# Hybrid layer step: modulated projections, window attention, pooled mixing, residual layer norm

A Trainium2 kernel in raw Bass, and a series of changes to it. Each change is traced through the code, then its result is given.

The kernel normalises nine 128-token tiles of `x_all`, transposes them into `xnT`, modulates them with shift and scale vectors computed from `cT`, and splits the result into `h_hi` and `h_lo`. TensorE walks the list `UNITS`: projection, pooling (`z`) and gate-row (`r`) products go into three rotating banks of `proj_ps`, which ScalarE or VectorE frees through `act_free` and `dve_free`. GpSimd computes the low halves of weights and the windowed sums in `sA` and `sB`, while the attention steps of `SLOTS` are interleaved with the units. The output stage multiplies the mixed tiles by `w_out`, adds the scaled residual and applies a layer norm in `yr`. Semaphores order all the engines and DMAs, and several SBUF regions are shared by tensors with different lifetimes.

## The inputs

The reference program's inputs, by name, type and shape:

~~~text
x_prompt: float32 [1, 1024, 1024]
x_sample: float32 [8, 16, 1024]
cache_k: float32 [1, 8, 128, 2, 64]
cache_v: float32 [1, 8, 128, 2, 64]
state_pool: float32 [1, 8, 15, 512]
c_prompt: float32 [1, 1024]
c_sample: float32 [8, 1024]
w_ada: float32 [1, 1024, 3072]
b_ada: float32 [1, 3072]
w_in: float32 [1, 1024, 2304]
attn_sinks: float32 [1, 8]
w_pool: float32 [1, 4, 128, 128]
pool_scale: float32 [1, 512]
w_out: float32 [1, 1024, 1024]
ln_g: float32 [1, 1024]
ln_b: float32 [1, 1024]
~~~

## The kernel

This version passes the check below. Parts that the changes do not touch are left out, as marked.

~~~python
import concourse.bass as bass
from concourse import mybir
import numpy as np
F32 = mybir.dt.float32
F32R = mybir.dt.float32r
ALU = mybir.AluOpType
ACT = mybir.ActivationFunctionType
AX = mybir.AxisListType
P = 128
D = 1024
SEQ = 1024
NSEQ = 8
LS = 16
TOK = SEQ + NSEQ * LS
KT = D // P
TILES = TOK // P
NCH = 3
CW = TOK // NCH
PW2 = SEQ - 2 * CW
HD = 64
QB = 64
NQ = 16
WIN = 128
HIST = 15
NSP = NSEQ // 2
NSTEP = NQ + NSP
ALPHA = float(2.0 ** 0.25)
EPS = 1e-5
SCALE = HD ** -0.5
UE = HIST + SEQ
UW = UE + NSEQ * (HIST + LS)
UB = (UW + 7) // 8 * 8
ADA = [0, 2, 1, 3, 4, 5]
K_BLK, V_BLK = 0, 1
GA_BLK = [2, 3, 4, 5]
Q_BLK = [6, 7, 8, 9]
GROUPS = [3, 2, 1, 0]
U_BLK = [10 + 2 * GROUPS.index(g) for g in range(4)]
GP_BLK = [11 + 2 * GROUPS.index(g) for g in range(4)]
NBLK = 18
RAW = 4
XS = 6
KVS = 4
def unit_list():
    units = []
    for c in range(NCH):
        units += [("k", 0, c), ("v", 0, c)]
    units += [("ga", j, c) for j in range(4) for c in range(NCH)]
    units += [("q", j, c) for j in range(4) for c in range(NCH)]
    for s, g in enumerate(GROUPS):
        for c in range(NCH):
            units.append(("u", g, c))
            if s and c == 0:
                units += [("z", GROUPS[s - 1], i) for i in range(NCH)]
        units += [("gp", g, c) for c in range(NCH - 1)]
        if s == 3:
            units += [("r", row, half) for row in range(2) for half in range(2)]
        units.append(("gp", g, NCH - 1))
    units += [("z", GROUPS[3], c) for c in range(NCH)]
    return units
UNITS = unit_list()
NU = len(UNITS)
BLOCK_OF = {"k": [K_BLK], "v": [V_BLK], "ga": GA_BLK, "q": Q_BLK, "u": U_BLK, "gp": GP_BLK}
def block_of(n):
    kind, j, _ = UNITS[n]
    return BLOCK_OF[kind][j] if kind in BLOCK_OF else None
LAST_UNIT = {block_of(n): n for n in range(NU) if block_of(n) is not None}
FIRST_UNIT = {block_of(n): n for n in reversed(range(NU)) if block_of(n) is not None}
LAST_PROJ = max(LAST_UNIT.values())
FREED_BY_ACT = ("v", "u", "r")
def freed_count(n):
    act = UNITS[n][0] in FREED_BY_ACT
    return act, sum((UNITS[m][0] in FREED_BY_ACT) == act for m in range(n + 1))
def count(kinds, n):
    return sum(UNITS[m][0] in kinds for m in range(n + 1))
def unit_index(kind, j, c):
    return UNITS.index((kind, j, c))
GATES = [n for n in range(NU) if UNITS[n][0] in ("ga", "gp")]
PLACES = [n for n in range(28, LAST_PROJ) if block_of(n) is not None] + [NU + m for m in range(2 * TILES)]
SLOTS = {PLACES[(5 * s) // 4]: [s] for s in range(NSTEP + 2)}
def keys_of(i):
    if i >= NQ:
        return WIN, LS
    nk = min(i + 1, 3) * QB
    return min(nk, WIN), max(nk - WIN, 0)
def seconds(i):
    return sum(keys_of(s)[1] > 0 for s in range(i + 1))
def hybrid_step(nc, x_all, cT_d, bT_d, w_ada, w_in, w_out, w_pool, pscale_d, sinkp_d, sinks_d, kcT, vc, kc_tail, vc_tail,
                histT, ln_g, ln_b, ident_d, sel_d, ebc_d, brow_d, cos_d, sin_d,
                y_out, kT_out, vT_out, upT_out, usT_out, kcT_out, vc_out):
    top = [nc.sbuf_base + 31 & ~31]
    def place(name, shape, dt=F32, at=None):
        size = 4
        for s in shape[1:]:
            size *= s
        if at is None:
            at = top[0]
            top[0] = (at + size + 31) & ~31
        return nc.alloc_sbuf_tensor_at(name, shape, dt, offset=at)
    def region(size):
        at = top[0]
        top[0] = (at + size + 31) & ~31
        return at
    r_h = region(2 * KT * TOK * 4)
    h_hi = place("h_hi", [P, KT, TOK], F32R, at=r_h)
    h_lo = place("h_lo", [P, KT, TOK], F32R, at=r_h + KT * TOK * 4)
    wo_hi = place("wo_hi", [P, KT, D], F32R, at=r_h)
    wo_lo = place("wo_lo", [P, KT, D], F32R, at=r_h + KT * TOK * 4)
    r_mx = region(KT * TOK * 4)
    xnT = place("xnT", [P, KT, TOK], at=r_mx)
    mixed = place("mixed", [P, KT, TOK], at=r_mx)
    r_q = region(4 * TOK * 4)
    qP = place("qP", [P, NQ, 4, QB], at=r_q)
    qS = place("qS", [P, NSEQ, 4, LS], at=r_q + NQ * 4 * QB * 4)
    xs = place("xs", [P, XS, D], at=r_q)
    wada_late = place("wada_late", [P, KT, 512], at=r_q)
    wada = [place(f"wada{i}", [P, KT, 512], at=r_h + o * TOK * 4) for i, o in enumerate((0, KT, KT // 2, KT + KT // 2))]
    r_a = top[0]
    Vc = place("Vc", [P, NQ, P])
    r_p = top[0]
    assert r_q + XS * D * 4 <= r_p
# ... lines 122 to 126 left out
    kT = place("kT", [P, TOK])
    th = place("th", [P, 2, CW])
    Ks = place("Ks", [P, KVS, 2, WIN])
    Vs = place("Vs", [P, KVS, 2, P])
    r_u = region(3 * UB * 4)
    rt1 = place("rt1", [P, 2, CW], at=r_u)
    rt2 = place("rt2", [P, 2, CW], at=r_u + 2 * CW * 4)
    cosT = place("cosT", [P, TOK], at=r_u + 4 * CW * 4)
    sinT = place("sinT", [P, TOK], at=r_u + 4 * CW * 4 + TOK * 4)
    assert 4 * CW * 4 + 2 * TOK * 4 <= 3 * UB * 4
    uext = place("uext", [P, UW], at=r_u)
    sA = place("sA", [P, UW], at=r_u + UB * 4)
    sB = place("sB", [P, UW], at=r_u + 2 * UB * 4)
    gateB = place("gateB", [P, 2, D], at=r_u)
    w_raw = place("w_raw", [P, RAW, KT, P])
# ... lines 142 to 152 left out
    m_lo = place("m_lo", [P, 2, KT, P], F32R, at=r_hl + 2 * KT * P * 4)
    part = place("part", [P, 2, 512])
    wp = place("wp", [P, 4, P])
    vnew = place("vnew", [LS, NSEQ, P])
# ... lines 157 to 187 left out
    proj_ps = nc.alloc_psum_tensor("proj_ps", [P, 3, 512], F32)
    s_ps = nc.alloc_psum_tensor("s_ps", [P, 2, 512], F32)
    t_ps = nc.alloc_psum_tensor("t_ps", [P, 2, 512], F32)
    o_ps = nc.alloc_psum_tensor("o_ps", [P, 512], F32)
    sem = nc.alloc_semaphore
    ld_c = sem("ld_c"); ld_id = sem("ld_id"); ld_small = sem("ld_small"); ld_cs = sem("ld_cs"); ld_brow = sem("ld_brow")
    ld_ada = [sem(f"ld_ada{i}") for i in range(4)]
    ld_late = sem("ld_late")
    ld_x = [sem(f"ld_x{i}") for i in range(XS)]
# ... lines 197 to 213 left out
    def cols(c):
        return slice(CW * c, CW * (c + 1))
    block = nc.Block()
    with block as block:
        @block.sync
        def _(sp):
            sp.dma_start(cT[:], cT_d).then_inc(ld_c, 16)
            def load_ada(a):
                sp.dma_start(wada[a][:], w_ada[ADA[a]]).then_inc(ld_ada[a], 16)
            def load_x(t):
                if t >= XS:
                    sp.wait_ge(xt_done, 2 * (t - XS + 1))
                sp.dma_start(xs[:, t % XS, :], x_all[t]).then_inc(ld_x[t % XS], 16)
            def load_w(b):
                if b >= RAW:
                    sp.wait_ge(whi_done, b - RAW + 1)
                    sp.wait_ge(wlo_done, b - RAW + 1)
                sp.dma_start(w_raw[:, b % RAW], w_in[b]).then_inc(ld_w[b % RAW], 16)
            def load_w_out(k):
                b = NBLK + k
                sp.wait_ge(whi_done, b - RAW + 1)
                if k < RAW:
                    sp.wait_ge(wlo_done, b - RAW + 1)
                elif k % 2 == 0:
                    sp.wait_ge(wlo_v, (k - RAW) // 2 + 1)
                else:
                    sp.wait_ge(wlo_done, NBLK + (k - RAW) // 2 + 1)
                sp.dma_start(wo_raw[:, b % RAW], w_out[k]).then_inc(ld_w[b % RAW], 16)
            def load_kv(p):
                pair = slice(2 * p, 2 * p + 2)
                sp.dma_start(Ks[:, p], kcT[pair].rearrange("s p t -> p s t")).then_inc(ld_kv[p], 16)
                sp.dma_start(Vs[:, p], vc[pair].rearrange("s p d -> p s d")).then_inc(ld_kv[p], 16)
            def samples_u():
                return uext[:, UE:UW].rearrange("p (s t) -> p s t", t=HIST + LS)
            def load_history(s):
                if s == 0:
                    sp.wait_ge(rope_done, 15)
                else:
                    sp.wait_ge(d_done, s)
                    sp.wait_ge(st_u, 32 * s)
                sp.dma_start(samples_u()[:, :, 0:HIST], histT[GROUPS[s]]).then_inc(ld_hist, 16)
            def store_u(s):
                g = GROUPS[s]
                sp.wait_ge(act_free, freed_count(unit_index("u", g, NCH - 1))[1])
                sp.dma_start(upT_out[g], uext[:, UE - HIST:UE]).then_inc(st_u, 16)
                sp.dma_start(usT_out[g], samples_u()[:, :, LS:HIST + LS]).then_inc(st_u, 16)
            load_ada(0)
            load_x(0)
            sp.dma_start(ident[:], ident_d).then_inc(ld_id, 16)
            sp.dma_start(sel[:], sel_d).then_inc(ld_id, 16)
            sp.dma_start(bT[:], bT_d).then_inc(ld_id, 16)
            load_x(1)
            load_x(2)
            load_ada(1)
            load_w(0)
            load_w(1)
            load_ada(2)
            load_ada(3)
            load_x(3)
            load_x(4)
            load_x(5)
            sp.dma_start(cosT[:], cos_d).then_inc(ld_cs, 16)
            sp.dma_start(sinT[:], sin_d).then_inc(ld_cs, 16)
            load_x(6)
            load_x(7)
            load_x(8)
            load_w(2)
            sp.dma_start(ebc[:], ebc_d).then_inc(ld_small, 16)
            sp.dma_start(wp[:], w_pool).then_inc(ld_small, 16)
            sp.dma_start(psc[:], pscale_d).then_inc(ld_small, 16)
            sp.dma_start(skp[:], sinkp_d).then_inc(ld_small, 16)
            sp.dma_start(sks[:], sinks_d).then_inc(ld_small, 16)
            load_w(3)
            sp.wait_ge(xt_done, 2 * TILES)
            sp.dma_start(wada_late[:], w_ada[ADA[4]]).then_inc(ld_late, 16)
            load_w(4)
            sp.wait_ge(ada_done, 5)
            sp.dma_start(wada_late[:], w_ada[ADA[5]]).then_inc(ld_late, 16)
            load_w(5)
            sp.wait_ge(ada_evac, 6)
            sp.dma_start(part[9:10, :, :], brow_d).then_inc(ld_brow, 16)
            load_w(6)
            load_w(7)
            load_w(8)
            sp.wait_ge(rope_done, NCH)
            sp.dma_start(kT_out, kT[:, SEQ - WIN:TOK]).then_inc(st_k, 16)
            sp.wait_ge(act_free, NCH)
            sp.dma_start(vT_out, vT[:, SEQ - WIN:TOK]).then_inc(st_v, 16)
            sp.dma_start(kcT_out, kc_tail).then_inc(st_misc, 16)
            sp.dma_start(vc_out, vc_tail).then_inc(st_misc, 16)
            load_w(9)
            load_w(10)
# ... lines 306 to 326 left out
            for k in range(RAW, KT):
                load_w_out(k)
            sp.wait_ge(unit_done, LAST_PROJ + 1)
            sp.dma_start(lnG[:], ln_g.to_broadcast([P, D])).then_inc(ld_ln, 16)
            sp.dma_start(lnB[:], ln_b.to_broadcast([P, D])).then_inc(ld_ln, 16)
            sp.wait_ge(whi_done, NBLK + KT)
            sp.wait_ge(wlo_v, KT // 2)
            sp.wait_ge(wlo_done, NBLK + KT // 2)
            for t in range(TILES):
                if t >= 2:
                    sp.wait_ge(r_done, 2 * (t - 1))
                sp.dma_start(xf[:, t % 2, :], x_all[t]).then_inc(ld_xf[t % 2], 16)
                if t >= 1:
                    sp.wait_ge(yb_done, t)
                    sp.dma_start(y_out[t - 1], yr[:, (t - 1) % 2, :]).then_inc(st_y[(t - 1) % 2], 16)
            last = TILES - 1
            for half in range(2):
                w = slice(512 * half, 512 * (half + 1))
                sp.wait_ge(yb_done, TILES + half)
                sp.dma_start(y_out[last][:, w], yr[:, last % 2, w]).then_inc(st_y[last % 2], 16)
            sp.wait_ge(st_y[0], 16 * (TILES // 2 + 2))
            sp.wait_ge(st_y[1], 16 * (TILES // 2))
            sp.wait_ge(st_k, 16)
            sp.wait_ge(st_v, 16)
            sp.wait_ge(st_u, 32 * 4)
            sp.wait_ge(st_misc, 16 * 2)
        @block.tensor
        def _(pe):
            def ada(a):
                if a < 4:
                    w = wada[a]
                    pe.wait_ge(ld_ada[a], 16)
                else:
                    w = wada_late
                    pe.wait_ge(ld_late, 16 * (a - 3))
                if a == 0:
                    pe.wait_ge(c_done, 1)
                if a >= 2:
                    pe.wait_ge(ada_evac, a - 1)
                for k in range(KT):
                    g = 32 * (k % 4)
                    mm = pe.matmul(s_ps[g:g + 32, a % 2, :], cpad[:, k, :], w[:, k, :], start=(k < 4), stop=(k >= 4), tile_position=(0, g))
                mm.then_inc(ada_done, 1)
            def select(a):
                pe.wait_ge(ada_evac, a + 1)
                if a:
                    pe.wait_ge(mod_done, a)
                for m in range(4):
                    mm = pe.matmul(o_ps[:, 9 * m:9 * m + 9], part[:, a % 2, P * m:P * (m + 1)], sel[:], start=True, stop=True)
                mm.then_inc(sel_done, 1)
            def x_transpose(t):
                pe.wait_ge(xn_done, t + 1)
                if t == 0:
                    pe.wait_ge(ld_id, 48)
                for h in range(2):
                    if t:
                        pe.wait_ge(xte_a if h else xte_v, t)
                    for k in range(4):
                        mm = pe.transpose(t_ps[:, h, P * k:P * (k + 1)], xs[:, t % XS, P * (4 * h + k):P * (4 * h + k + 1)], ident[:])
                    mm.then_inc(xt_done, 1)
            def wait_bank(n):
                if n >= 3:
                    act, v = freed_count(n - 3)
                    pe.wait_ge(act_free if act else dve_free, v)
            def unit(n, slices=range(KT)):
# ... lines 392 to 395 left out
                if kind == "z":
                    pe.wait_ge(d_done, GROUPS.index(j) + 1)
                    pe.wait_ge(ld_small, 80)
                    dd = sB if j % 2 == 0 else sA
                    mm = pe.matmul(bank[:, 0:CW], wp[:, j, :], dd[:, cols(c)], start=True, stop=True)
                elif kind == "r":
                    pe.wait_ge(ld_brow, 16)
                    mm = pe.matmul(bank[:], ebc[:, j, :], part[:, c, :], start=True, stop=True)
                else:
                    b = block_of(n)
                    w = b % 2
                    if n == FIRST_UNIT[b] and slices[0] == 0:
                        pe.wait_ge(whi_done, b + 1)
                        pe.wait_ge(wlo_done, b + 1)
                    if kind == "k":
                        for k in slices:
                            if k % 2 == 0:
                                pe.wait_ge(hhi_done, 4 * c + k // 2 + 1)
                            pe.matmul(bank[:, 0:CW], w_hi[:, w, k, :], h_hi[:, k, cols(c)], start=(k == 0), stop=False)
                            pe.matmul(bank[:, 0:CW], w_lo[:, w, k, :], h_hi[:, k, cols(c)], start=False, stop=False)
                        for k in slices:
                            if k % 2 == 0:
                                g = 4 * c + k // 2
                                pe.wait_ge(hlo_p if g % 2 else hlo_v, g // 2 + 1)
                            mm = pe.matmul(bank[:, 0:CW], w_hi[:, w, k, :], h_lo[:, k, cols(c)], start=False, stop=(k == KT - 1))
                    else:
                        for k in slices:
                            hi, lo = h_hi[:, k, cols(c)], h_lo[:, k, cols(c)]
                            pe.matmul(bank[:, 0:CW], w_hi[:, w, k, :], hi, start=(k == 0), stop=False)
                            pe.matmul(bank[:, 0:CW], w_hi[:, w, k, :], lo, start=False, stop=False)
                            mm = pe.matmul(bank[:, 0:CW], w_lo[:, w, k, :], hi, start=False, stop=(k == KT - 1))
                if slices[-1] == KT - 1:
                    mm.then_inc(unit_done, 1)
            def v_transposes(m):
                pe.wait_ge(vte_done, m - 1) if m >= 2 else pe.wait_ge(xte_a if m else xte_v, TILES)
                if m == 0:
                    pe.wait_ge(act_free, NCH)
                for i in range(4):
                    if m < 4:
                        c = 4 * m + i
                        w = P if c < NQ - 1 else QB
                        mm = pe.transpose(t_ps[0:w, m % 2, P * i:P * (i + 1)], vT[:, QB * c:QB * c + w], ident[:])
                    else:
# ... lines 439 to 441 left out
            def scores(i):
                pe.wait_ge(rope_done, NCH + 3 * NCH + min(QB * i // CW, NCH - 1) + 1)
                if i == 0:
                    pe.wait_ge(ada_evac, 6)
# ... lines 446 to 504 left out
            def slot(i):
                if 0 <= i - 2 < NSTEP:
                    values(i - 2)
                if 0 <= i - 1 < NSTEP:
                    p_transposes(i - 1)
                if i < NSTEP:
                    scores(i)
            def output_half(t, halves, k):
                for half in halves:
                    o = proj_ps[:, (NU + 2 * t + half) % 3, :]
                    w = slice(512 * half, 512 * (half + 1))
                    pe.matmul(o, m_hi[:, t % 2, k, :], wo_hi[:, k, w], start=(k == 0), stop=False)
                    pe.matmul(o, m_hi[:, t % 2, k, :], wo_lo[:, k, w], start=False, stop=False)
                    mm = pe.matmul(o, m_lo[:, t % 2, k, :], wo_hi[:, k, w], start=False, stop=(k == KT - 1))
                    if k == KT - 1:
                        mm.then_inc(y_done, 1)
# ... lines 521 to 548 left out
            for t in range(TILES):
                pe.wait_ge(mhi_done, t + 1)
                if t == 0:
                    pe.wait_ge(mlo_v, 1)
                    wait_bank(NU)
                    wait_bank(NU + 1)
                    for k in range(KT):
                        pe.wait_ge(whi_done, NBLK + k + 1)
                        pe.wait_ge(wlo_v if k % 2 == 0 else wlo_done, (0 if k % 2 == 0 else NBLK) + k // 2 + 1)
                        output_half(0, (0, 1), k)
                    for i in SLOTS.get(NU, []) + SLOTS.get(NU + 1, []):
# ... lines 560 to 562 left out
                for half in range(2):
                    m = 2 * t + half
                    if m < 3:
                        wait_bank(NU + m)
                    else:
                        pe.wait_ge(g_done, m - 2)
# ... lines 569 to 573 left out
        def _(act):
            def normalise(t):
                act.wait_ge(rstd_done, t + 1)
                act.activation(xs[:, t % XS, :], xs[:, t % XS, :], ACT.Identity, bias=nmr[:, t:t + 1], scale=rstd[:, t:t + 1]).then_inc(xn_done, 1)
            def evac_ada(a):
                act.wait_ge(ada_done, a + 1)
                if a >= 2:
                    act.wait_ge(sel_done, min(a - 1, 4))
                act.activation(part[:, a % 2, :], s_ps[:, a % 2, :], ACT.Identity, scale=0.5).then_inc(ada_evac, 1)
            def evac_xt(t):
                act.wait_ge(xt_done, 2 * t + 2)
                act.activation(xnT[:, 4:8, P * t:P * (t + 1)], t_ps[:, 1, :].rearrange("p (k t) -> p k t", t=P), ACT.Copy).then_inc(xte_a, 1)
            def h_high(c, groups=range(4)):
                for g in groups:
                    act.wait_ge(hx_done, 4 * c + g + 1)
                    act.activation(h_hi[:, 2 * g:2 * g + 2, cols(c)], xnT[:, 2 * g:2 * g + 2, cols(c)], ACT.Copy).then_inc(hhi_done, 1)
            def w_high(b):
                act.wait_ge(ld_w[b % RAW], 16 * (b // RAW + 1))
                if b >= 2:
                    act.wait_ge(unit_done, LAST_UNIT[b - 2] + 1)
                act.activation(w_hi[:, b % 2], w_raw[:, b % RAW], ACT.Copy).then_inc(whi_done, 1)
            def evac_unit(n):
# ... lines 596 to 607 left out
                elif kind == "u":
# ... lines 609 to 615 left out
                    if c < 2:
                        act.activation(uext[:, HIST + CW * c:HIST + CW * (c + 1)], src, ACT.Copy).then_inc(act_free, 1)
                    else:
                        act.activation(uext[:, HIST + 2 * CW:UE], src[:, 0:PW2], ACT.Copy)
                        act.activation(uext[:, UE:UW].rearrange("p (s t) -> p s t", t=HIST + LS)[:, :, HIST:],
                                       src[:, PW2:CW].rearrange("p (s t) -> p s t", t=LS), ACT.Copy).then_inc(act_free, 1)
                else:
                    if j == 0 and c == 0:
# ... lines 624 to 648 left out
            def wo_high(k):
                i = NBLK + k
                act.wait_ge(ld_w[i % RAW], 16 * (i // RAW + 1))
                act.activation(wo_hi[:, k, :], wo_raw[:, i % RAW, :], ACT.Copy).then_inc(whi_done, 1)
            def mixed_high(t):
                act.wait_ge(mix_done, 2 * t + 2 if t < TILES - 1 else NSTEP)
                act.wait_ge(dve_free, freed_count(unit_index("z", GROUPS[3], t // 3))[1])
                if t >= 2:
                    act.wait_ge(y_done, 2 * (t - 1))
                act.activation(m_hi[:, t % 2], mixed[:, :, P * t:P * (t + 1)], ACT.Copy).then_inc(mhi_done, 1)
# ... lines 659 to 694 left out
            for n in range(6, NU):
# ... lines 696 to 701 left out
                if b is not None and LAST_UNIT[b] == n and b + 2 < NBLK:
                    w_high(b + 2)
            act.wait_ge(unit_done, LAST_PROJ + 1)
            wo_high(0)
            mixed_high(0)
# ... lines 707 to 715 left out
        def _(dve):
            steps = [0]
            def link(ins):
                steps[0] += 1
                ins.then_inc(dve_step, 1)
                dve.wait_ge(dve_step, steps[0])
            def stats(t, src):
                b = t % 2
                dve.bn_stats(bnst[:, b, 0:6], src[:, 0:512])
                link(dve.bn_stats(bnst[:, b, 6:12], src[:, 512:1024]))
                mean_var(t)
            def mean_var(t):
                b = t % 2
                link(dve.bn_aggr(mv[:, b, :], bnst[:, b, :]))
                dve.tensor_scalar(nmu[:, t:t + 1], mv[:, b, 0:1], -1.0, None, ALU.mult)
                dve.tensor_scalar(veps[:, t:t + 1], mv[:, b, 1:2], EPS, None, ALU.add).then_inc(stats_done, 1)
            def x_stats(t):
                dve.wait_ge(ld_x[t % XS], 16 * (t // XS + 1))
                stats(t, xs[:, t % XS, :])
            def evac_xt(t):
                dve.wait_ge(xt_done, 2 * t + 1)
                dve.tensor_copy(xnT[:, 0:4, P * t:P * (t + 1)], t_ps[:, 0, :].rearrange("p (k t) -> p k t", t=P)).then_inc(xte_v, 1)
            def modulation(a):
                dve.wait_ge(sel_done, a + 1)
                if a == 0:
                    dve.wait_ge(ld_id, 48)
                ci = ADA[a]
                dst = shT if ci < 2 else s1T
                k0 = 4 * (ci % 2)
                dve.scalar_tensor_tensor(dst[:, k0:k0 + 4, :], o_ps[:, 0:36].rearrange("p (k s) -> p k s", s=9), 0.0 if ci < 2 else 1.0,
                                         bT[:, 4 * ci:4 * ci + 4].unsqueeze(2).to_broadcast([P, 4, 9]), ALU.add, ALU.add).then_inc(mod_done, 1)
            def h_chunk(c, groups=range(4)):
# ... lines 748 to 755 left out
                for g in groups:
                    for k in (2 * g, 2 * g + 1):
                        x = xnT[:, k, CW * c:CW * c + pw]
                        last = dve.tensor_scalar(x, x, s1T[:, k, 0:1], shT[:, k, 0:1], ALU.mult, ALU.add)
                    last.then_inc(hx_done, 1)
                for g in groups:
                    if g % 2 == 0:
# ... lines 763 to 765 left out
            def evac_unit(n):
# ... lines 767 to 770 left out
                if kind in ("k", "q"):
# ... lines 772 to 789 left out
                    if c == 2:
                        a, b = (x[:, r, pw:CW].rearrange("p (s t) -> p s t", t=LS) for x in (rt1, rt2))
                        last = dve.tensor_tensor(qS[:, :, j, :], a, b, ALU.add)
                    last.then_inc(rope_done, 1)
                elif kind in ("ga", "gp"):
                    i = count(("ga", "gp"), n) - 1
# ... lines 796 to 806 left out
            def pool_mean(g):
                w = 2 << g
                s, d = (sA, sB) if g % 2 == 0 else (sB, sA)
                dve.wait_ge(sum_done, GROUPS.index(g) + 1)
                link(dve.tensor_tensor(fix[:, 0:w - 1], s[:, HIST:HIST + w - 1], invc[:, 0:w - 1], ALU.mult))
                dve.scalar_tensor_tensor(d[:, w - 1:SEQ], s[:, HIST + w - 1:UE], 1.0 / w, uext[:, HIST + w - 1:UE], ALU.mult, ALU.subtract)
                dve.tensor_tensor(d[:, 0:w - 1], fix[:, 0:w - 1], uext[:, HIST:HIST + w - 1], ALU.subtract)
                def samples(x):
                    return x[:, UE:UW].rearrange("p (s t) -> p s t", t=HIST + LS)[:, :, HIST:]
                dve.scalar_tensor_tensor(d[:, SEQ:TOK].rearrange("p (s t) -> p s t", t=LS), samples(s), 1.0 / w, samples(uext),
                                         ALU.mult, ALU.subtract).then_inc(d_done, 1)
            def evac_v(m):
                dve.wait_ge(vt_done, m + 1)
                if m < 4:
                    if m < 3:
                        dve.tensor_copy(Vc[:, 4 * m:4 * m + 4, :], t_ps[:, m % 2, :].rearrange("p (c d) -> p c d", d=P)).then_inc(vte_done, 1)
                    else:
                        dve.tensor_copy(Vc[:, 12:15, :], t_ps[:, 1, 0:3 * P].rearrange("p (c d) -> p c d", d=P))
                        dve.tensor_copy(Vc[0:QB, 15, :], t_ps[0:QB, 1, 3 * P:4 * P]).then_inc(vte_done, 1)
                else:
                    dve.tensor_copy(vnew[:, 4 * (m - 4):4 * (m - 3), :], t_ps[0:LS, m % 2, :].rearrange("p (c d) -> p c d", d=P)).then_inc(vte_done, 1)
            def mix(i):
                dve.wait_ge(pv_done, i + 1)
                if i < NQ:
                    g = mixed[:, 0:4, QB * i:QB * (i + 1)]
                    dve.scalar_tensor_tensor(g, o_ps[:, 0:256].rearrange("p (j t) -> p j t", t=QB), 0.5, g, ALU.mult, ALU.mult).then_inc(mix_done, 1)
                else:
                    for e in range(2):
                        t0 = SEQ + LS * (2 * (i - NQ) + e)
                        g = mixed[:, 0:4, t0:t0 + LS]
                        last = dve.scalar_tensor_tensor(g, o_ps[:, HD * e:HD * (e + 1)].rearrange("p (j t) -> p j t", t=LS), 0.5, g, ALU.mult, ALU.mult)
                    last.then_inc(mix_done, 1)
            def slot(i):
                if 0 <= i - 2 < NSTEP:
# ... lines 841 to 870 left out
            dve.scalar_tensor_tensor(cpad[:, :, 0:9], thc[:], 1.0, cT[:], ALU.add, ALU.mult).then_inc(c_done, 1)
            for m in range(HIST):
                last = dve.memset(invc[:, m:m + 1], 1.0 / (m + 1))
            link(last)
            x_stats(0)
            x_stats(1)
# ... lines 877 to 903 left out
            after = {6: [0, 1], 7: [2, 3], 8: [4, 5]}
            for n in range(6, NU):
                if n == 9:
                    dve.wait_ge(ld_small, 16 * 5)
                    dve.tensor_scalar(psc2[:], psc[:], 0.5, None, ALU.mult)
                    dve.tensor_scalar(nsp[:], skp[:], -1.0, None, ALU.mult)
                    link(dve.tensor_scalar(nss[:], sks[:], -1.0, None, ALU.mult))
                kind, j, c = UNITS[n]
                evac_unit(n)
                if kind == "gp" and c == (NCH - 1 if j != GROUPS[3] else 0):
                    pool_mean(j)
                for m in after.get(n, []):
                    evac_v(m)
                for i in SLOTS.get(n, []):
                    slot(i)
            def wo_low(k):
                dve.wait_ge(whi_done, NBLK + k + 1)
                dve.tensor_tensor(wo_lo[:, k, :], wo_raw[:, (NBLK + k) % RAW, :], wo_hi[:, k, :].bitcast(F32), ALU.subtract).then_inc(wlo_v, 1)
            wo_low(0)
            dve.wait_ge(mhi_done, 1)
            dve.tensor_tensor(m_lo[:, 0], mixed[:, :, 0:P], m_hi[:, 0].bitcast(F32), ALU.subtract).then_inc(mlo_v, 1)
            for k in range(2, KT, 2):
                wo_low(k)
            for t in range(TILES):
                row = 0 if t < TILES - 1 else 1
                for half in range(2):
                    m = 2 * t + half
                    w = slice(512 * half, 512 * (half + 1))
                    r = yr[:, t % 2, w]
                    dve.wait_ge(y_done, m + 1)
                    if m == 0:
                        dve.wait_ge(act_free, freed_count(unit_index("r", 1, 1))[1])
                        dve.wait_ge(whi_done, NBLK + KT)
                        dve.wait_ge(wlo_done, NBLK + KT // 2)
                    if t >= 2 and half == 0:
                        dve.wait_ge(st_y[t % 2], 16 * (t // 2))
                    dve.tensor_tensor(r, proj_ps[:, (NU + m) % 3, :], gateB[:, row, w], ALU.mult).then_inc(g_done, 1)
                    dve.wait_ge(g_done, m + 1)
                    dve.wait_ge(ld_xf[t % 2], 16 * (t // 2 + 1))
                    dve.scalar_tensor_tensor(r, xf[:, t % 2, w], ALPHA, r, ALU.mult, ALU.add).then_inc(r_done, 1)
                    dve.wait_ge(r_done, m + 1)
                    last = dve.bn_stats(bnst[:, (TILES + t) % 2, 6 * half:6 * half + 6], r)
                    if half:
                        link(last)
                        mean_var(TILES + t)
                        dve.wait_ge(stats_done, TILES + t + 1)
                        if t == 0:
                            dve.wait_ge(ld_ln, 32)
                        r = yr[:, t % 2, :]
                        link(dve.scalar_tensor_tensor(r, r, nmu[:, TILES + t:TILES + t + 1], lnG[:], ALU.add, ALU.mult))
                        dve.wait_ge(rstd_done, TILES + t + 1)
                        for w in [slice(0, D)] if t < TILES - 1 else [slice(0, 512), slice(512, D)]:
                            dve.scalar_tensor_tensor(r[:, w], r[:, w], rstd[:, TILES + t:TILES + t + 1], lnB[:, w], ALU.mult, ALU.add).then_inc(yb_done, 1)
                    for i in SLOTS.get(NU + m, []):
                        slot(i)
        @block.gpsimd
        def _(pool):
            steps = [0]
            def link(ins):
                steps[0] += 1
                ins.then_inc(pool_step, 1)
                pool.wait_ge(pool_step, steps[0])
            def inv_std(t):
                pool.wait_ge(stats_done, t + 1)
                power = pool.tensor_tensor(rstd[:, t:t + 1], veps[:, t:t + 1], mhalf[:], ALU.pow)
                if t < TILES:
                    link(power)
                    power = pool.tensor_tensor(nmr[:, t:t + 1], nmu[:, t:t + 1], rstd[:, t:t + 1], ALU.mult)
                power.then_inc(rstd_done, 1)
            def w_low(b):
                pool.wait_ge(whi_done, b + 1)
                pool.tensor_tensor(w_lo[:, b % 2], w_raw[:, b % RAW], w_hi[:, b % 2].bitcast(F32), ALU.subtract).then_inc(wlo_done, 1)
            def h_low(c, groups=(1, 3)):
                for g in groups:
                    pool.wait_ge(hhi_done, 4 * c + g + 1)
                    w = slice(2 * g, 2 * g + 2)
                    pool.tensor_tensor(h_lo[:, w, cols(c)], xnT[:, w, cols(c)], h_hi[:, w, cols(c)].bitcast(F32), ALU.subtract).then_inc(hlo_p, 1)
            def window_sums(s, part):
                g = GROUPS[s]
                if s == 0 and part == 0:
                    pool.wait_ge(rope_done, 15)
                    link(pool.memset(uext[:, 0:HIST], 0.0))
                pool.wait_ge(act_free, freed_count(unit_index("u", g, 1 + part))[1])
                if part:
                    pool.wait_ge(ld_hist, 16 * (s + 1))
                elif s:
                    pool.wait_ge(unit_done, unit_index("z", GROUPS[s - 1], NCH - 1) + 1)
                src, lag = uext, 1
                for m in range(g + 1):
                    dst = sA if m % 2 == 0 else sB
                    end = HIST + 2 * CW - (lag - 1)
                    a, b = (end, UW) if part else (2 * lag - 1, end)
                    ins = pool.tensor_tensor(dst[:, a:b], src[:, a:b], src[:, a - lag:b - lag], ALU.add)
                    if m < g or not part:
                        link(ins)
                    src, lag = dst, 2 * lag
                if part:
                    ins.then_inc(sum_done, 1)
            pool.wait_ge(consts_v, 1)
            inv_std(0)
            inv_std(1)
            inv_std(2)
            w_low(0)
            h_low(0, (1,))
            w_low(1)
            inv_std(3)
            h_low(0, (3,))
            inv_std(4)
            inv_std(5)
            h_low(1)
            inv_std(6)
            inv_std(7)
            inv_std(8)
            h_low(2)
            for b in range(2, NBLK):
                s = (b - 12) // 2 if b < NBLK - 1 else 3
                if b >= 12 and (b % 2 == 0):
                    window_sums(s, 0)
                w_low(b)
                if b >= 12 and (b % 2 == 0):
                    window_sums(s, 1)
            window_sums(3, 0)
            window_sums(3, 1)
            for k in range(1, KT, 2):
                pool.wait_ge(whi_done, NBLK + k + 1)
                pool.tensor_tensor(wo_lo[:, k, :], wo_raw[:, (NBLK + k) % RAW, :], wo_hi[:, k, :].bitcast(F32), ALU.subtract).then_inc(wlo_done, 1)
            for t in range(TILES):
                if t + 1 < TILES:
# ... lines 1032 to 1035 left out
def head_dims():
    return np.concatenate([np.r_[16 * q:16 * q + 16, 32 + 16 * q:32 + 16 * q + 16] for q in range(2)])
def projection_columns():
    perm = head_dims()
    pair = [np.r_[HD * j:HD * (j + 1), HD * (4 + j):HD * (5 + j)] for j in range(4)]
    qpair = [np.r_[HD * j + perm, HD * (4 + j) + perm] for j in range(4)]
    k = 512 + np.r_[perm, HD + perm]
    v = 640 + np.arange(P)
    ga = [768 + p for p in pair]
    pooled = [a for g in GROUPS for a in (1280 + P * g + np.arange(P), 1792 + P * g + np.arange(P))]
    return np.concatenate([k, v, *ga, *qpair, *pooled])
def tables():
    pos = np.concatenate([np.arange(SEQ), np.tile(1024 + np.arange(LS), NSEQ)]).astype(np.float32)
    half = HD // 2
    inv = (10000.0 ** (-np.arange(half) / half)).astype(np.float32)
    ang = (inv[:, None] * pos[None, :]).astype(np.float64)
    perm = head_dims()
    rows = np.r_[perm, perm]
    cos = np.cos(ang).astype(np.float32)[rows % half]
    sin = np.sin(ang).astype(np.float32)[rows % half] * np.where(rows < half, -1.0, 1.0).astype(np.float32)[:, None]
    ident = np.eye(P, dtype=np.float32)
    sel = np.zeros((P, 9), np.float32)
# ... lines 1058 to 1064 left out
    ebc[9, :, :] = 1.0
    return cos, np.ascontiguousarray(sin), ident, sel, ebc
def kernel(x_prompt, x_sample, cache_k, cache_v, state_pool, c_prompt, c_sample, w_ada, b_ada, w_in, attn_sinks, w_pool,
           pool_scale, w_out, ln_g, ln_b):
    import concourse.bacc as bacc
    from concourse.bass_utils import run_bass_kernel_spmd
    A = np.asarray
# ... lines 1072 to 1078 left out
    arrays = {
# ... lines 1080 to 1088 left out
        "sinks_d": np.tile(np.repeat(sinks.reshape(2, 4).T, LS, axis=0), (2, 1)),
# ... lines 1090 to 1106 left out
    args = {n: nc.dram_tensor(n, a.shape, mybir.dt.from_np(a.dtype), kind="ExternalInput").ap() for n, a in arrays.items()}
    args.update({n: nc.dram_tensor(n, s, F32, kind="ExternalOutput").ap() for n, s in outs.items()})
# ... lines 1109 to 1114 left out
    def sample_cache(old, new):
        return np.concatenate([old.reshape(NSEQ, WIN - LS, 2, HD), new[WIN:].reshape(NSEQ, LS, 2, HD)], 1)[None]
# ... lines 1117 to 1121 left out
~~~

## The check

Each version is built for the chip and then run in the instruction-level simulator with its race detector on. The run must end, and the outputs must be finite and agree with the reference within bounds. A version can fail by a data race (a PSUM bank conflict among them), a semaphore race, a deadlock, NaN or inf, wrong values, a read of memory that it has not written, or a refusal by the build. The simulator fills memory that was never written with NaN and refuses most reads of bytes that still belong to an earlier tile.

## Change 1, to the kernel above

~~~diff
--- before.py
+++ after.py
@@ -942,7 +942,7 @@
                     dve.wait_ge(ld_xf[t % 2], 16 * (t // 2 + 1))
                     dve.scalar_tensor_tensor(r, xf[:, t % 2, w], ALPHA, r, ALU.mult, ALU.add).then_inc(r_done, 1)
                     dve.wait_ge(r_done, m + 1)
-                    last = dve.bn_stats(bnst[:, (TILES + t) % 2, 6 * half:6 * half + 6], r)
+                    last = dve.bn_stats(bnst[:, t % 2, 6 * half:6 * half + 6], r)
                     if half:
                         link(last)
                         mean_var(TILES + t)
@@ -991,8 +991,7 @@
                 src, lag = uext, 1
                 for m in range(g + 1):
                     dst = sA if m % 2 == 0 else sB
-                    end = HIST + 2 * CW - (lag - 1)
-                    a, b = (end, UW) if part else (2 * lag - 1, end)
+                    a, b = (HIST + 2 * CW, UW) if part else (2 * lag - 1, HIST + 2 * CW)
                     ins = pool.tensor_tensor(dst[:, a:b], src[:, a:b], src[:, a - lag:b - lag], ALU.add)
                     if m < g or not part:
                         link(ins)
~~~

The change makes the output-stage `bn_stats` select its `bnst` half by `t % 2`, and makes every level of `window_sums` split its two parts at `HIST + 2 * CW`. Two things are to be checked: whether the columns of `sA` and `sB` that part 1 reads below the split still hold the preceding level's sums, and whether `mean_var(TILES + t)` aggregates the `bnst` half that `bn_stats` filled.

`HIST + 2 * CW` is column 783. For group 3 the levels m = 0 to 3 write `sA`, `sB`, `sA`, `sB`, and part 0 runs all four, each under `link`, before part 1 starts. Its level 2 rewrites `sA[:, 7:783]` and its level 3 rewrites `sB[:, 15:783]`. Part 1's level 1 reads `sA[:, 781:783]` for level-0 sums and meets level-2 sums; its level 2 meets level-3 sums in `sB[:, 779:783]`. This is a fault, confined to pooled values of tokens 768 to 781 in groups 2 and 3.

`mean_var(TILES + t)` computes `b = t % 2` from its own argument, so it aggregates half `(9 + t) % 2`. `bn_stats` now fills half `t % 2`, always the other half. Tile 0 aggregates the input-stage statistics left in half 1. Tile 1 aggregates half 0, which tile 0 filled, and each later tile takes its predecessor's.

`nmu` and `rstd` therefore normalise all nine tiles of `yr` with another tile's mean and variance. The stale sums start in twelve tokens; the wrong statistics reach every row of `y_out`.

Verdict: it gives wrong values.

Result: the version gave wrong values.

~~~text
output 0 (1, 1024, 1024): relative error 1.452e-01 (under 2e-2 is asked for); farthest at (0, 34, 74): 8.498485565185547 for 4.894927501678467
output 1 (8, 16, 1024): relative error 1.307e-01 (under 2e-2 is asked for); farthest at (3, 0, 851): 8.827022552490234 for 5.842691421508789
output 2 (1, 1, 128, 2, 64): relative error 6.524e-07 (under 2e-2 is asked for); farthest at (0, 0, 102, 0, 22): -2.5735249519348145 for -2.573519706726074
output 3 (1, 1, 128, 2, 64): relative error 6.370e-07 (under 2e-2 is asked for); farthest at (0, 0, 15, 1, 33): 1.881521224975586 for 1.8815182447433472
output 4 (1, 1, 15, 512): relative error 6.447e-07 (under 2e-2 is asked for); farthest at (0, 0, 11, 277): 2.6286308765411377 for 2.6286356449127197
[cut]
~~~

## Change 2, to the kernel above

~~~diff
--- before.py
+++ after.py
@@ -942,7 +942,7 @@
                     dve.wait_ge(ld_xf[t % 2], 16 * (t // 2 + 1))
                     dve.scalar_tensor_tensor(r, xf[:, t % 2, w], ALPHA, r, ALU.mult, ALU.add).then_inc(r_done, 1)
                     dve.wait_ge(r_done, m + 1)
-                    last = dve.bn_stats(bnst[:, (TILES + t) % 2, 6 * half:6 * half + 6], r)
+                    last = dve.bn_stats(bnst[:, t % 2, 6 * half:6 * half + 6], r)
                     if half:
                         link(last)
                         mean_var(TILES + t)
~~~

The change makes the output-stage `bn_stats` choose its half of `bnst` by `t % 2` in place of `(TILES + t) % 2`. Two things are to be checked: whether `mean_var(TILES + t)` aggregates the same half of `bnst` that the two `bn_stats` calls of tile `t` wrote, and whether every earlier `bn_aggr` read of a half has finished before that half is written again.

`TILES` is 9, and `mean_var` takes `b = t % 2` from the argument it is given. Called as `mean_var(TILES + t)`, it runs `bn_aggr` on half `(9 + t) % 2`, which is half 1 for even `t` and half 0 for odd `t`. Both `bn_stats` calls of tile `t` now write half `t % 2`. The two halves never agree. Tile 0 aggregates half 1, which still holds the statistics of an odd input tile of `x`. Tile 1 aggregates half 0, filled by output tile 0, and every later tile aggregates its predecessor.

The last reader of half `t % 2` before tile `t` writes it is tile `t - 1`, since `(9 + t - 1) % 2` equals `t % 2`. For tile 0 it is the input stage. That read sits in `link(dve.bn_aggr(...))`, which waits on `dve_step`, so it has finished and there is no race.

Every semaphore count is as it was and all bytes are initialised, so the kernel ends. `nmu` and `veps` carry another tile's mean and variance, and every row stored to `y_out` is normalised wrongly.

Verdict: it gives wrong values.

Result: the version gave wrong values.

~~~text
output 0 (1, 1024, 1024): relative error 1.448e-01 (under 2e-2 is asked for); farthest at (0, 34, 74): 8.498485565185547 for 4.894927501678467
output 1 (8, 16, 1024): relative error 1.307e-01 (under 2e-2 is asked for); farthest at (3, 0, 851): 8.827022552490234 for 5.842691421508789
output 2 (1, 1, 128, 2, 64): relative error 6.524e-07 (under 2e-2 is asked for); farthest at (0, 0, 102, 0, 22): -2.5735249519348145 for -2.573519706726074
output 3 (1, 1, 128, 2, 64): relative error 6.370e-07 (under 2e-2 is asked for); farthest at (0, 0, 15, 1, 33): 1.881521224975586 for 1.8815182447433472
output 4 (1, 1, 15, 512): relative error 6.447e-07 (under 2e-2 is asked for); farthest at (0, 0, 11, 277): 2.6286308765411377 for 2.6286356449127197
[cut]
~~~

## Change 3, to the kernel above

~~~diff
--- before.py
+++ after.py
@@ -272,10 +272,12 @@
             load_x(3)
             load_x(4)
             load_x(5)
+            load_ada(2)
+            load_ada(3)
+            load_x(6)
+            load_x(7)
             sp.dma_start(cosT[:], cos_d).then_inc(ld_cs, 16)
             sp.dma_start(sinT[:], sin_d).then_inc(ld_cs, 16)
-            load_x(6)
-            load_x(7)
             load_x(8)
             load_w(2)
             sp.dma_start(ebc[:], ebc_d).then_inc(ld_small, 16)
@@ -355,7 +357,6 @@
             def ada(a):
                 if a < 4:
                     w = wada[a]
-                    pe.wait_ge(ld_ada[a], 16)
                 else:
                     w = wada_late
                     pe.wait_ge(ld_late, 16 * (a - 3))
~~~

The change adds `load_ada(2)` and `load_ada(3)` calls after `load_x(5)`, moves `load_x(6)` and `load_x(7)` ahead of the `cosT` and `sinT` loads, and drops the wait on `ld_ada[a]` in `ada`. Two things are to be checked: whether each `wada[a]` has landed before the matmuls of `ada(a)` read it, and whether every write to `wada[2]` and `wada[3]` is ordered against other accesses to those bytes.

`wada[0]` is `[P, KT, 512]` in fp32, 2 MiB, and `load_ada(0)` raises `ld_ada[0]` by 16 when it has landed. `ada(0)` is left with one wait, `pe.wait_ge(c_done, 1)`. VectorE raises `c_done` after the instruction that makes `cpad` from `thc` and `cT`. `cT` is only 36 KiB, sent ahead of `wada[0]`, and that instruction touches no byte of `wada`. The Trainium skill's page on DMA says that only the full completion count shows that data has landed. At 436 GB/s the 2 MiB need almost 5 µs, and nothing in `ada` holds the matmul back for them. The first matmuls read `w[:, k, :]` in a region that no earlier transfer filled. On a chip they would multiply leftover SBUF bytes.

The repeated `load_ada(2)` and `load_ada(3)` are a second fault. `load_x(5)` has no wait, so they rewrite both buffers without regard to the first loads or to the matmuls that read them. `ada(2)` waits for `ada_evac` 1, which follows `ada(0)`, so the read of `wada[0]` is met before any read of these two buffers.

Verdict: it reads memory that it has not written, or goes out of bounds.

Result: the version read memory that it had not written, or went out of bounds.

~~~text
RuntimeError: Attempt to read data for sbuf tensor wada0_59 (id: 16) accessed memory that's uninitialized
~~~
